# A change to a kernel

A Trainium2 kernel in raw Bass. Each change is traced through the code before it is run; then its result is given, and at the end why.

## The inputs

From the reference program:

~~~python
D_MODEL = 1024
BATCH = 1
SEQ = 256
DEPTH = 2
DEC_BATCH = 8
DEC_SEQ = 4
PAST_LEN = 2048
PAGE_SIZE = 128
N_MIXERS = 2
N_A_LAYERS = (DEPTH + 1) // 2
N_B_LAYERS = DEPTH // 2
MIX_WIDTH = D_MODEL // 2
N_MEM = 256
N_XHEADS = 4
XHEAD_DIM = (D_MODEL // 2) // N_XHEADS
XATTN_WIDTH = N_XHEADS * XHEAD_DIM
CONV_A_WIDTH = 31
CONV_B_WIDTH = 3
N_EXPERTS = 64
TOP_K = 8
N_GROUPS = 8
TOPK_GROUPS = 4
EXPERT_FF = D_MODEL // 4
SHARED_FF = EXPERT_FF
ROUTED_SCALE = 2.5
EXPERT_BLOCK = 128
LN_EPS = 1e-5
DEEPNORM_ALPHA = (2 * DEPTH) ** 0.25
DEEPNORM_BETA = (8 * DEPTH) ** -0.25
kernel_name = "interleaved_conv_memxattn_moe_step"
_drawn_inputs = setup_inputs
def setup_inputs(seed: int = 0) -> dict:
    key = jax.random.key(seed)
    ks = iter(jax.random.split(key, 40))
    def nrm(shape, scale):
        return jax.random.normal(next(ks), shape, jnp.float32) * scale
    d, c, f, e = D_MODEL, MIX_WIDTH, EXPERT_FF, N_EXPERTS
    beta = DEEPNORM_BETA
    win_a = 2 * c + XATTN_WIDTH
    win_b = 3 * c + XATTN_WIDTH
    w_kv = jnp.concatenate([nrm((DEPTH, d, XATTN_WIDTH), d ** -0.5),
                            nrm((DEPTH, d, XATTN_WIDTH), d ** -0.5 * beta)], axis=-1)
    return {
        "x_prompt": nrm((BATCH, SEQ, d), 1.0),
        "x_sample": nrm((DEC_BATCH, DEC_SEQ, d), 1.0),
        "mem_prompt": nrm((BATCH, N_MEM, d), 1.0),
        "cache_mem_k": nrm((DEPTH, DEC_BATCH, N_MEM, N_XHEADS, XHEAD_DIM), 1.0),
        "cache_mem_v": nrm((DEPTH, DEC_BATCH, N_MEM, N_XHEADS, XHEAD_DIM), beta),
        "state_conv_a": nrm((N_A_LAYERS, DEC_BATCH, CONV_A_WIDTH - 1, c), 0.5),
        "state_conv_b": nrm((N_B_LAYERS, DEC_BATCH, CONV_B_WIDTH - 1, c), 0.5),
        "w_in_a": nrm((N_A_LAYERS, d, win_a), d ** -0.5),
        "conv_a_w": nrm((N_A_LAYERS, CONV_A_WIDTH, c), CONV_A_WIDTH ** -0.5),
        "conv_a_b": nrm((N_A_LAYERS, c), 0.02),
        "norm_a_g": 1.0 + nrm((N_A_LAYERS, c), 0.02),
        "norm_a_b": nrm((N_A_LAYERS, c), 0.02),
        "w_in_b": nrm((N_B_LAYERS, d, win_b), d ** -0.5),
        "conv_b_w": nrm((N_B_LAYERS, CONV_B_WIDTH, c), CONV_B_WIDTH ** -0.5),
        "w_kv": w_kv,
        "w_out": nrm((DEPTH, c + XATTN_WIDTH, d), (c + XATTN_WIDTH) ** -0.5 * beta),
        "ln1_g": 1.0 + nrm((DEPTH, d), 0.02),
        "ln1_b": nrm((DEPTH, d), 0.02),
        "w_router": nrm((DEPTH, d, e), d ** -0.5),
        "router_bias": nrm((DEPTH, e), 0.01),
        "w_gate": nrm((DEPTH, e, d, f), d ** -0.5),
        "w_up": nrm((DEPTH, e, d, f), d ** -0.5),
        "w_down": nrm((DEPTH, e, f, d), f ** -0.5 * beta),
        "ws_gate": nrm((DEPTH, d, SHARED_FF), d ** -0.5),
        "ws_up": nrm((DEPTH, d, SHARED_FF), d ** -0.5),
        "ws_down": nrm((DEPTH, SHARED_FF, d), SHARED_FF ** -0.5 * beta),
        "ln2_g": 1.0 + nrm((DEPTH, d), 0.02),
        "ln2_b": nrm((DEPTH, d), 0.02),
    }
def setup_inputs(seed=0):
    import zlib
    import numpy as np
    out = dict(_drawn_inputs(seed))
    spreads = {}
    factors = {'norm_a_b': 2.751}
    for name, (base, spread) in spreads.items():
        noise = np.random.default_rng([zlib.crc32(name.encode()), seed]).standard_normal(out[name].shape)
        drawn = base * np.exp(spread * noise) if base else spread * noise
        out[name] = __import__('jax').numpy.asarray(drawn.astype(out[name].dtype))
    for name, factor in factors.items():
        out[name] = (out[name] * factor).astype(out[name].dtype)
    return out
~~~

## The kernel

This version passes the check below. Parts that the changes do not touch are left out, as marked.

~~~python
from contextlib import ExitStack
import concourse.bass as bass
from concourse import mybir
F32 = mybir.dt.float32
F32R = mybir.dt.float32r
BF16 = mybir.dt.bfloat16
I32 = mybir.dt.int32
ALU = mybir.AluOpType
ACT = mybir.ActivationFunctionType
AX = mybir.AxisListType
P = 128
D = 1024
C = D // P
SEQ, NB, NS = 256, 8, 4
TOK = SEQ + NB * NS
ROWS = [P, P, NB * NS]
START = [0, P, 2 * P]
T = len(ROWS)
# ... lines 19 to 21 left out
DEPTH = 2
# ... lines 23 to 26 left out
E, FF = 64, 256
GROUPS, TOP_GROUPS, ROUTED = 8, 4, 2.5
PAIRS = E // 2
WIN = 64
PASSES = -(-TOK // WIN)
# ... lines 32 to 34 left out
MIX_TILES = [13, 14]
FIRST_TILE = [0, MIX_TILES[0] + 3 * PAIRS]
NORM_ORDER = [[2, 0, 1], [0, 1, 2]]
NORM1_GROUPS = [[2, 0], [1]]
SUMS = 5
BANKS = 7
def job_list(layer):
# ... lines 42 to 44 left out
    jobs = [(("xT", t, hf), "act" if hf == 0 else "dve") for t in range(T) for hf in range(2)]
    small = [(("params",), "act")] + [(("hist", q), "dve") for q in range(2 if layer == 0 else 1)]
    if layer == 0:
        jobs += [(("g", m), "act") for m in range(4)] + small + [(("a", m), "dve") for m in range(4)]
    else:
        jobs = memory + jobs + [(("c", m), "act") for m in range(4)] + small
        jobs += [(("h", m), "dve") for m in range(4)] + [(("b", m), "act") for m in range(4)]
    jobs += [(("q", m), "act") for m in range(4)]
    if layer == 0:
        jobs += memory
    jobs += [(("newp",), "act"), (("news",), "act")]
    jobs += [(("sc", hp, t), "act") for hp in range(2) for t in range(2)]
    jobs += [(("KT", b, hp), "act") for b in range(NB) for hp in range(2)]
    jobs += [(("scs",), "act")]
    jobs += [(("PT", h), "act") for h in range(H)]
    jobs += [(("o", h), "act") for h in range(H)]
    jobs += [(("PTs",), "act"), (("os",), "act"), (("osT",), "act")]
# ... lines 62 to 68 stand in the diff
    jobs += [(("rank", t), "dve") for t in range(T)] + [(("count",), "dve")]
    return jobs
def number_jobs():
    table, count, turn = {}, {"pe": 0, "act": 0, "dve": 0}, 0
    for layer in range(DEPTH):
        holder = {}
        for name, drainer in job_list(layer):
# ... lines 76 to 79 left out
            count["pe"] += 1
            count[drainer] += 1
            table[(layer, *name)] = (bank, count["pe"], drainer, count[drainer], holder.get(bank))
# ... lines 83 to 85 left out
def build_program(nc, I, O):
    with ExitStack() as ctx:
        sem = lambda name: ctx.enter_context(nc.semaphore(name))
        sb = lambda name, shape, dt=F32: ctx.enter_context(nc.sbuf_tensor(name, shape, dt))
# ... lines 90 to 92 left out
        xT = sb("xT", [P, C, TOK])
# ... lines 94 to 99 left out
        iota_win = sb("iota_win", [P, WIN])
        iota_tok = sb("iota_tok", [P, TOK])
        valid = sb("valid", [P, T])
        tokid = sb("tokid", [P, T, 2])
        thresholds = sb("thresholds", [1, PASSES - 1])
        passes = sb("passes", [1, DEPTH], I32)
        passes_f = sb("passes_f", [1, 8])
# ... lines 107 to 140 left out
        xb = sb("xb", [P, 2, 3, C, P], BF16)
        xb2 = sb("xb2", [P, C, P], BF16)
        xb2m = sb("xb2m", [P, C, P], BF16)
        ranks = sb("ranks", [P, PAIRS + 1, 2 * T])
        gparts = sb("gparts", [P, PAIRS + 1, 6 * T], BF16)
        score = sb("score", [P, T, E])
        cand = sb("cand", [P, T, E])
        mask = sb("mask", [P, T, E])
        gates = sb("gates", [P, T, E])
        xs = sb("xs", [P, 2, C, P])
        yh = sb("yh", [P, D], F32R)
        yl = sb("yl", [P, D], F32R)
        yf = sb("yf", [P, D])
        selb = sb("selb", [P, 2, T, P], BF16)
        back = sb("back", [P, 2, TOK], F32R)
        rankc = sb("rankc", [P, 2, T, 2])
        cols = sb("cols", [P, 2, T, 8], BF16)
        slotv = sb("slotv", [P, 2, 2])
        sg = sb("sg", [P, FF])
# ... lines 160 to 165 stand in the diff
        mem_loaded = [sem(f"mem_loaded{layer}") for layer in range(DEPTH)]
        small_loaded = [sem(f"small_loaded{layer}") for layer in range(DEPTH)]
        router_loaded = [sem(f"router_loaded{layer}") for layer in range(DEPTH)]
        ln_loaded = sem("ln_loaded")
# ... lines 170 to 173 left out
        filled = sem("filled")
# ... lines 175 to 181 left out
        centred = sem("centred")
        var_ready = sem("var_ready")
        rstd_ready = sem("rstd_ready")
        ln_done = sem("ln_done")
# ... lines 186 to 194 stand in the diff
        stored = sem("stored")
        y_stored = sem("y_stored")
        hist_stored = sem("hist_stored")
        cols_ready = sem("cols_ready")
# ... lines 199 to 208 left out
        yh_done = sem("yh_done")
        yl_done = sem("yl_done")
        yf_done = sem("yf_done")
        combined = sem("combined")
# ... lines 213 to 219 stand in the diff
        def wait_norm(eng, s, q, t):
            eng.wait_ge(s, T * q + NORM_ORDER[q % 2].index(t) + 1)
        def psum_of(layer, *name):
            return ps[:, JOBS[(layer, *name)][0], :]
        def wait_filled(eng, layer, *name):
            eng.wait_ge(filled, JOBS[(layer, *name)][1])
# ... lines 226 to 231 stand in the diff
            for layer in range(DEPTH):
                g = FIRST_TILE[layer]
                for n in range(MIX_TILES[layer]):
                    uses[(g + n) % SLOTS] += 2 if n == MIX_TILES[layer] - 2 else 1
# ... lines 236 to 240 left out
        def tile_at(layer, n):
            return ring[:, (FIRST_TILE[layer] + n) % SLOTS, :]
        def wait_tile(eng, layer, n):
            g = FIRST_TILE[layer] + n
            eng.wait_ge(landed[g % SLOTS], landing[g])
        IN_PARTS = [["g", "a", "q"], ["c", "h", "b", "q"]]
        tiles = []
        for layer in range(DEPTH):
            ins = [(("in", i), (part, 3)) for i, part in enumerate(IN_PARTS[layer])]
# ... lines 250 to 254 left out
        def tile_no(layer, what, i=0):
            return [name for name, _ in tiles[layer]].index((what, i))
        def last_job(layer, n):
            return tiles[layer][n][1]
        def wait_tile_used(eng, g):
# ... lines 260 to 263 left out
            if n < MIX_TILES[layer]:
                wait_filled(eng, layer, *last_job(layer, n))
            else:
                pair, part = divmod(n - MIX_TILES[layer], 3)
                eng.wait_ge(tile_used, 2 * (PAIRS * layer + pair) + (2 if part == 2 else 1))
# ... lines 269 to 271 left out
        for layer in range(DEPTH):
# ... lines 273 to 279 left out
        def _(sp):
            sp.dma_start(x[:, 0:2, :], I["x_prompt"][0].rearrange("(t p) d -> p t d", p=P)).then_inc(x_loaded, 16)
            sp.dma_start(x[0:ROWS[2], 2, :], I["x_sample"].rearrange("b s d -> (b s) d")).then_inc(x_loaded, 16)
# ... lines 283 to 311 left out
            for layer in range(DEPTH):
                more = more_sems[layer]
                for n in range(MIX_TILES[layer]):
                    load_tile(layer, n)
                    if n == (2 if layer == 0 else 1):
                        if layer == 1:
                            sp.wait_ge(gathered, 2 * (PAIRS + 1))
# ... lines 319 to 326 left out
                for b in range(2):
                    for c in range(3):
                        wait_tile_used(sp, g0 + 3 * b + c - SLOTS)
                        load_pair(b, b, c)
                with sp.Fori(1, PAIRS // 2) as j:
                    for b in range(2):
                        for c in range(3):
                            sp.wait_ge(tile_used, 2 * PAIRS * layer + 4 * j + 2 * b - 4 + (2 if c == 2 else 1))
                            load_pair(2 * j + b, b, c)
                sp.wait_ge(passes_ready, layer + 1)
                npass = sp.value_load(passes[0:1, layer:layer + 1], min_val=1, max_val=PASSES)
                with sp.If(npass > 1):
                    sp.wait_ge(added, SUMS * PAIRS * (layer + 1))
                    with sp.Fori(1, npass) as p:
                        with sp.Fori(0, PAIRS) as k:
                            sp.wait_ge(more["added"], SUMS * PAIRS * (p - 1) + SUMS * k + 1)
                            for c in range(3):
# ... lines 344 to 350 stand in the diff
            sp.wait_ge(ln_done, T * 2 * DEPTH)
            sp.dma_start(O[1].rearrange("b s d -> (b s) d"), x[0:ROWS[2], 2, :]).then_inc(y_stored, 16)
            sp.wait_ge(y_stored, 48)
            sp.wait_ge(stored, 16 * 4 * DEPTH)
            sp.wait_ge(hist_stored, 16)
        @block.gpsimd
        def _(pool):
# ... lines 358 to 365 left out
            pool.iota(iota_win[:, :], pattern=[[1, WIN]], base=0, channel_multiplier=0,
                      allow_small_or_imprecise_dtypes=True)
            pool.iota(iota_tok[:, :], pattern=[[1, TOK]], base=1, channel_multiplier=0,
# ... lines 369 to 380 left out
            pool.affine_select(out=valid[:, 2:3], in_=valid[:, 2:3], compare_op=ALU.is_gt, fill=0.0,
                               base=ROWS[2], pattern=[[0, 1]], channel_multiplier=-1).then_inc(consts_ready, 1)
            load_norm(0)
            pool.dma_start(O[6][0, :, 0:26, :], I["state_conv_a"][0, :, 4:30, :]).then_inc(hist_stored, 16)
            for layer in range(DEPTH):
# ... lines 386 to 394 left out
                               ).then_inc(stored, 16)
                wait_drained(pool, layer, "kv", 1, 1)
                pool.dma_start(O[3][layer, 0].rearrange("(m p) h d -> p m (h d)", p=P), kv[:, :, CH:2 * CH]
# ... lines 398 to 403 stand in the diff
        @block.scalar
        def _(act):
            copy = lambda out, in_: act.activation(out, in_, ACT.Copy)
            def norm_std(q):
                act.activation(spare[:, :], eps[:, :], ACT.Sqrt)
                for t in NORM_ORDER[q % 2]:
                    wait_norm(act, var_ready, q, t)
                    act.activation(rstd[0:ROWS[t], t:t + 1], mv[0:ROWS[t], t, 1:2], ACT.Sqrt,
                                   bias=eps[0:ROWS[t], :]).then_inc(rstd_ready, 1)
            def drain(layer, *name):
                wait_filled(act, layer, *name)
                return psum_of(layer, *name)
# ... lines 416 to 434 left out
            for layer in range(DEPTH):
                more = more_sems[layer]
                done = drained["act"]
                def drain_memT():
                    for m in range(2):
                        for hf in range(2):
                            b = drain(layer, "memT", m, hf)
                            copy(memT[:, 4 * hf:4 * hf + 4, P * m:P * m + P], b.rearrange("p (c r) -> p c r", c=4)
                                 ).then_inc(done, 1)
                def drain_kv():
                    wait_filled(act, layer, "memT", 1, 1)
                    for n in range(2):
                        for m in range(2):
                            b = drain(layer, "kv", n, m)
                            copy(kv[:, m, 512 * n:512 * n + 512], b).then_inc(done, 1)
                    for hp in range(2):
                        b = drain(layer, "kT", hp)
                        copy(kT[:, 2 * hp:2 * hp + 2, :], b.rearrange("p (h q) -> p h q", h=2)).then_inc(done, 1)
                if layer == 1:
                    drain_memT()
                    norm_std(1)
                    act.wait_ge(ln_done, 6 * layer)
# ... lines 457 to 469 left out
                if layer == 1:
                    for m in range(4):
                        b = drain(layer, "b", m)
                        copy(ct[:, m, :], b[:, 0:TOK]).then_inc(done, 1)
                for m in range(4):
                    b = drain(layer, "q", m)
                    copy(qT[:, m, :], b[:, 0:TOK]).then_inc(done, 1)
# ... lines 477 to 480 left out
                b = drain(layer, "newp")
                copy(y[0:np_, 2, 0:CH], b[0:np_, :]).then_inc(done, 1)
                b = drain(layer, "news")
                copy(y[0:ns_, 2, CH:2 * CH], b[0:ns_, :]).then_inc(done, 1)
                for j, (hp, t) in enumerate([(hp, t) for hp in range(2) for t in range(2)]):
# ... lines 486 to 491 left out
                    ins.then_inc(done, 1)
                for s in range(NB):
                    for hp in range(2):
                        b = drain(layer, "KT", s, hp)
                        copy(KT[s % 2][:, 2 * hp:2 * hp + 2, :], b.rearrange("p (h q) -> p h q", h=2)
                             ).then_inc(done, 1)
                act.wait_ge(max_ready, 5 * layer + 5)
                act.activation(Ps[:, :], ps[:, BANKS, 0:MEM], ACT.Exp, bias=mx[:, 8:9], scale=SCALE,
                               accum_out=sums[:, 8:9]).then_inc(done, 1)
                for h in range(H):
                    b = drain(layer, "PT", h)
                    copy(PT[:, h, :, :], b.rearrange("p (m q) -> p m q", m=2)).then_inc(done, 1)
                for h in range(H):
                    b = drain(layer, "o", h)
                    copy(catT[:, CC + h, 0:SEQ], b[:, 0:SEQ]).then_inc(done, 1)
                b = drain(layer, "PTs")
                act.wait_ge(spread_cleared, layer + 1)
                bv = b[:, 0:2 * P].rearrange("p (g s n) -> p g s n", g=2 * H, s=NB)
                copy(spread[:, :, 0:36 * (NB - 1)].rearrange("p g (s z) -> p g s z", z=36)[:, :, :, 0:NS],
                     bv[:, :, 0:NB - 1, :])
                copy(spread[:, :, 36 * (NB - 1):MEM], bv[:, :, NB - 1, :]).then_inc(done, 1)
                b = drain(layer, "os")
                copy(PTs[:, 0, :], b[:, 0:P]).then_inc(done, 1)
                b = drain(layer, "osT")
                copy(catT[:, CC:C, SEQ:TOK], b[:, 0:P].rearrange("p (h q) -> p h q", h=H)).then_inc(done, 1)
                if layer == 0:
                    b = drain(layer, "var")
                    act.activation(sig[:, 1, :], b[:, 0:TOK], ACT.Sqrt, bias=eps[:, :], scale=1.0 / CH).then_inc(done, 1)
                if layer == 0:
                    for cc in range(CC):
                        act.wait_ge(conv_ready, cc + 1)
                        act.activation(catT[:, cc, :], ct[:, cc, :], ACT.Silu, bias=pcol[:, cc, 33:34],
                                       scale=pcol[:, cc, 32:33]).then_inc(mix_ready, 1)
                norm_std(2 * layer)
# ... lines 526 to 552 stand in the diff
                        ins = copy(xs[:, b, 4 * hf:4 * hf + 4, :].rearrange("p c s -> p (c s)"), ps[:, GATHER + hf, :])
                    ins.then_inc(xs_ready, 1)
                def round_y(k):
                    act.wait_ge(tile_used, 2 * PAIRS * layer + 2 * k + 2)
                    copy(yf[:, :], ps[:, DOWN:DOWN + 2, :].rearrange("p b n -> p (b n)")).then_inc(yf_done, 1)
                    act.wait_ge(yf_done, PAIRS * layer + k + 1)
                    copy(yh[:, :], yf[:, :]).then_inc(yh_done, 1)
                def step(k, b):
# ... lines 561 to 564 left out
                    copy(hT[:, :, :], ps[:, SMALL, 0:FF].rearrange("p (f s) -> p f s", f=2)).then_inc(hT_copied, 1)
# ... lines 566 to 574 left out
                act.wait_ge(passes_ready, layer + 1)
                npass = act.value_load(passes[0:1, layer:layer + 1], min_val=1, max_val=PASSES)
                with act.If(npass > 1):
                    with act.Fori(1, npass) as p:
                        with act.Fori(0, PAIRS) as k:
                            n = (p - 1) * PAIRS + k
                            act.wait_ge(more["gathered"], n + 1)
                            copy(xs[:, 0, :, :].rearrange("p c s -> p (c s)"),
                                 ps[:, GATHER:GATHER + 2, :].rearrange("p b n -> p (b n)")).then_inc(more["xs"], 1)
# ... lines 584 to 586 left out
                            copy(hT[:, :, :], ps[:, SMALL, 0:FF].rearrange("p (f s) -> p f s", f=2)
                                 ).then_inc(more["hTc"], 1)
                            act.wait_ge(more["down"], n + 1)
                            copy(yf[:, :], ps[:, DOWN:DOWN + 2, :].rearrange("p b n -> p (b n)")
                                 ).then_inc(more["yf"], 1)
                            act.wait_ge(more["yf"], n + 1)
                            copy(yh[:, :], yf[:, :]).then_inc(more["yh"], 1)
            norm_std(2 * DEPTH - 1)
        @block.vector
        def _(dve):
            links = [0]
            def link(ins):
                links[0] += 1
                ins.then_inc(dve_seq, 1)
                dve.wait_ge(dve_seq, links[0])
            done = drained["dve"]
            def drain(layer, *name):
                wait_filled(dve, layer, *name)
                return psum_of(layer, *name)
# ... lines 606 to 659 left out
            for layer in range(DEPTH):
# ... lines 661 to 727 left out
                drain(layer, "scs")
# ... lines 729 to 739 left out
                if layer == 0:
                    b = drain(layer, "mean")
# ... lines 742 to 744 left out
                    ins.then_inc(done, 1)
# ... lines 746 to 757 left out
                add_strips(x, x, drain(layer, "out", 2)).then_inc(done, 1)
# ... lines 759 to 762 left out
                for t, before in ((0, 2), (1, 0)):
                    for n in range(2):
                        b = drain(layer, "out", t, n)
                        xv = x[:, t, 512 * n:512 * n + 512]
                        dve.scalar_tensor_tensor(xv, xv, ALPHA, b, ALU.mult, ALU.add).then_inc(done, 1)
                        wait_drained(dve, layer, "out", t, n)
                        norm_half(x, t, n)
                        if n == 0:
# ... lines 771 to 787 stand in the diff
                wait_drained(dve, layer, "logits", NORM_ORDER[0][-1])
                dve.wait_ge(router_loaded[layer], 32)
                rbb = rb[:, :].unsqueeze(1).to_broadcast([P, T, E])
                link(dve.tensor_tensor(cand[:, :, :], score[:, :, :], rbb, ALU.add))
                for t in range(T):
                    for g in range(GROUPS):
                        ins = dve.max(top[:, t, g, :], cand[:, t, 8 * g:8 * g + 8])
                link(ins)
                link(dve.tensor_tensor(grp[:, :, 0:8], top[:, :, 0:8, 0], top[:, :, 0:8, 1], ALU.add))
                for t in range(T):
                    ins = dve.max(top[:, t, 8, :], grp[:, t, 0:8])
                link(ins)
                link(dve.memset(top[:, :, 8, TOP_GROUPS:8], -BIG))
# ... lines 801 to 803 left out
                link(ins)
                link(dve.tensor_scalar(grpr[:, :, 0:8], grpr[:, :, 0:8], BIG * 0.5, None, ALU.is_ge))
                link(dve.tensor_scalar(grp[:, :, 0:8], grpr[:, :, 0:8], BIG, -BIG, ALU.mult, ALU.add))
# ... lines 807 to 823 left out
                link(ins)
                link(dve.tensor_reduce(gsum[:, :], gates[:, :, :], AX.X, ALU.add))
                link(dve.reciprocal(gsum[:, :], gsum[:, :]))
                for t in range(T):
                    r = ROWS[t]
                    ins = dve.tensor_scalar(gates[0:r, t, :], gates[0:r, t, :], gsum[0:r, t:t + 1], ROUTED,
                                            ALU.mult, ALU.mult)
                link(ins)
                gv = gates[:, :, :].rearrange("p t (k h) -> p t k h", h=2)
                gp = gparts[:, 0:PAIRS, :].rearrange("p k (t h i) -> p t k h i", t=T, h=2)
                for i in range(3):
# ... lines 835 to 867 stand in the diff
                    dve.scalar_tensor_tensor(cand[0:r, t, :], b[0:r, 0:E], 1.0, mask[0:r, t, :], ALU.add, ALU.mult
                                             ).then_inc(done, 1)
# ... lines 870 to 891 stand in the diff
                    dve.tensor_copy(cols[:, b, :, 0:6], gparts[:, :, :].rearrange("p k f -> p (k f)")[
                        :, bass.ds(6 * T * k, 6 * T)].rearrange("p (t f) -> p t f", t=T))
                    dve.wait_ge(ready, n)
                    if shifted is not None:
                        dve.wait_ge(more["shift"], shifted)
# ... lines 897 to 900 left out
                def take_slotv(b):
                    for e in range(2):
                        dve.tensor_reduce(slotv[WIN * e:WIN * e + WIN, b, 0:1],
                                          ps[WIN * e:WIN * e + WIN, SMALL, FF + 3 * e:FF + 3 * e + 3], AX.X, ALU.add)
                    return dve.tensor_reduce(slotv[:, b, 1:2], ps[:, SMALL, FF + 6:FF + 8], AX.X, ALU.add)
# ... lines 906 to 923 left out
                def add_some(k, b, m0, m1):
                    for m in range(m0, m1):
                        dve.wait_ge(combined, SUMS * PAIRS * layer + SUMS * k + m + 1)
                        wait(dve, added, SUMS * PAIRS * layer + SUMS * k + m + 1 - SUMS)
                        add_back(m, b).then_inc(added, 1)
# ... lines 929 to 931 left out
                def select(k, b):
                    build_sel(k, b, iota_win, cols_ready, sel_built, s0 + k + 1)
                def step(k, b, first):
# ... lines 935 to 944 left out
                    dve.wait_ge(slotv_mm, s0 + k + 2)
                    take_slotv(1 - b).then_inc(slotv_ready, 1)
                    if not first:
# ... lines 948 to 953 stand in the diff
                step(0, 0, True)
                step(1, 1, False)
                with dve.Fori(1, PAIRS // 2) as j:
# ... lines 957 to 961 left out
                npass = dve.value_load(passes[0:1, layer:layer + 1], min_val=1, max_val=PASSES)
                with dve.If(npass > 1):
                    dve.wait_ge(added, SUMS * PAIRS * (layer + 1))
                    dve.tensor_copy(window[:, 0:WIN // 2], iota_win[:, 0:WIN // 2]).then_inc(more["added"], 1)
                    dve.tensor_copy(window[:, WIN // 2:], iota_win[:, WIN // 2:]).then_inc(more["shift"], 1)
                    with dve.Fori(1, npass) as p:
                        dve.wait_ge(more["shift"], p)
                        dve.tensor_scalar(window[:, :], window[:, :], float(WIN), None,
                                          ALU.add).then_inc(more["shift"], 1)
                        with dve.Fori(0, PAIRS) as k:
                            n = (p - 1) * PAIRS + k
                            build_sel(k, 0, window, more["cols"], more["sel"], n + 1, p + 1)
# ... lines 974 to 980 left out
                            dve.wait_ge(more["yh"], n + 1)
                            low_y().then_inc(more["yl"], 1)
                            for m in range(SUMS):
# ... lines 984 to 989 stand in the diff
                    norm_half(y, t, 1)
                    norm_stats(t)
                    if t > 0:
# ... lines 993 to 995 left out
        def _(pe):
            def start(layer, *name):
                bank, _, _, _, before = JOBS[(layer, *name)]
                if before is not None:
                    wait_drained(pe, *before)
                return ps[:, bank, :]
# ... lines 1002 to 1005 left out
            for layer in range(DEPTH):
# ... lines 1007 to 1009 left out
                def transpose_x(name, q, t):
                    if q >= 0:
                        wait_norm(pe, ln_done, q, t)
                    r = ROWS[t]
                    xv = x[0:r, t, :].rearrange("p (j c) -> p c j", c=C)
                    for hf in range(2):
# ... lines 1016 to 1018 left out
                        ins.then_inc(filled, 1)
# ... lines 1020 to 1027 left out
                def project_memory():
                    pe.wait_ge(mem_loaded[layer], 16)
                    for m in range(2):
                        mv_ = kv[:, m, :].rearrange("p (j c) -> p c j", c=C)
                        for hf in range(2):
# ... lines 1033 to 1035 left out
                            ins.then_inc(filled, 1)
                    wait_drained(pe, layer, "memT", 1, 1)
                    for n in range(2):
                        tn = tile_no(layer, "kv", n)
                        wait_tile(pe, layer, tn)
                        wt = tile_at(layer, tn).rearrange("p (c n) -> p c n", c=C)
# ... lines 1042 to 1074 left out
                for n, part in enumerate(IN_PARTS[layer]):
                    wait_tile(pe, layer, tile_no(layer, "in", n))
                    wt = tile_at(layer, tile_no(layer, "in", n)).rearrange("p (c n) -> p c n", c=C)
# ... lines 1078 to 1114 left out
                for s in range(NB):
                    if s % 4 == 0:
                        tn = tile_no(layer, "K", s // 4)
# ... lines 1118 to 1139 left out
                for h in range(H):
# ... lines 1141 to 1145 left out
                    ins.then_inc(filled, 1)
# ... lines 1147 to 1150 left out
                ins.then_inc(filled, 1)
                wait_drained(pe, layer, "PTs")
                b = start(layer, "os")
                for s in range(NB):
                    tn = tile_no(layer, "V", s // 4)
                    if s % 4 == 0:
                        wait_tile(pe, layer, tn)
# ... lines 1158 to 1163 left out
                ins.then_inc(filled, 1)
                wait_drained(pe, layer, "os")
                b = start(layer, "osT")
                turn(b[:, 0:P], PTs[:, 0, :], P, P).then_inc(filled, 1)
                if layer == 0:
# ... lines 1169 to 1172 left out
                    ins.then_inc(filled, 1)
                    pe.wait_ge(centred, 1)
                    b = start(layer, "var")
                    for cc in range(CC):
                        ins = pe.matmul(b[:, 0:TOK], ones[:, :], catT[:, cc, :], start=cc == 0, stop=cc == CC - 1)
                    ins.then_inc(filled, 1)
# ... lines 1179 to 1181 left out
                for n in range(2):
                    tn = tile_no(layer, "out", n)
                    wait_tile(pe, layer, tn)
                    wo.append(tile_at(layer, tn).rearrange("p (c n) -> p c n", c=C))
                strips(start(layer, "out", 2), catT, wo, C).then_inc(filled, 1)
                for t in range(2):
                    for n in range(2):
                        b = start(layer, "out", t, n)
                        for c in range(C):
# ... lines 1191 to 1196 stand in the diff
                    pe.wait_ge(router_loaded[layer], 32)
                    for t in group:
                        wait_drained(pe, layer, "x1T", t, 0)
                        wait_drained(pe, layer, "x1T", t, 1)
                        r = ROWS[t]
                        b = start(layer, "logits", t)
                        for c in range(C):
# ... lines 1204 to 1218 stand in the diff
                wait_drained(pe, layer, "sup", 1)
                strips(start(layer, "sdown", 2), qT, [wt[:, :, 512 * n:512 * n + 512] for n in range(2)], 2
                       ).then_inc(filled, 1)
                for t in range(2):
                    for n in range(2):
                        b = start(layer, "sdown", t, n)
                        for f in range(2):
                            ins = pe.matmul(b, qT[:, f, START[t]:START[t] + P], wt[:, f, 512 * n:512 * n + 512],
                                            start=f == 0, stop=f == 1)
                        ins.then_inc(filled, 1)
                pe.wait_ge(mask_ready, layer + 1)
                for t in range(T):
                    r = ROWS[t]
# ... lines 1232 to 1234 left out
                    pe.matmul(b[0:r, 0:E], tri[0:r, 0:r], mask[0:r, t, :], start=t == 0, stop=True).then_inc(filled, 1)
                b = start(layer, "count")
                for t in range(T):
                    ins = pe.matmul(b[:, 0:E], ones[:, :], mask[:, t, :], start=t == 0, stop=t == T - 1)
                ins.then_inc(filled, 1)
# ... lines 1240 to 1256 left out
                def hidden_mm(slot, b, c0, c1):
                    wt = ring[:, slot:slot + 2, :].rearrange("p u (e c f) -> p e c u f", e=2, c=C)
# ... lines 1259 to 1268 left out
                def down_mm(slot):
                    wt = ring[:, slot, :].rearrange("p (e f n) -> p e f n", e=2, f=2)
# ... lines 1271 to 1288 left out
                def gather(k, b):
# ... lines 1290 to 1293 left out
                    for hf in range(2):
                        gather_mm(b, hf).then_inc(gathered, 1)
                def combine(k, b, m0, m1):
# ... lines 1297 to 1300 left out
                    for m in range(m0, m1):
                        wait(pe, added, SUMS * PAIRS * layer + SUMS * k + m - 1)
                        combine_mm(m, b, b).then_inc(combined, 1)
# ... lines 1304 to 1306 left out
                def step(k, j, b, first):
# ... lines 1308 to 1321 left out
                    turn_hidden().then_inc(hT_done, 1)
                    if not first:
                        combine(k - 1, 1 - b, 4, SUMS)
                    pe.wait_ge(hT_copied, PAIRS * layer + k + 1)
# ... lines 1326 to 1332 stand in the diff
                step(0, 0, 0, True)
                step(1, 0, 1, False)
                with pe.Fori(1, PAIRS // 2) as j:
# ... lines 1336 to 1338 left out
                pe.wait_ge(passes_ready, layer + 1)
                npass = pe.value_load(passes[0:1, layer:layer + 1], min_val=1, max_val=PASSES)
                with pe.If(npass > 1):
                    pe.wait_ge(added, SUMS * PAIRS * (layer + 1))
                    with pe.Fori(1, npass) as p:
                        with pe.Fori(0, PAIRS) as k:
                            n = (p - 1) * PAIRS + k
                            pe.wait_ge(more["added"], SUMS * n + 1)
# ... lines 1347 to 1350 left out
                            pe.wait_ge(more["xs"], n + 1)
# ... lines 1352 to 1356 left out
                            pe.wait_ge(more["hTc"], n + 1)
                            down_mm(2).then_inc(more["down"], 1)
                            pe.wait_ge(more["yl"], n + 1)
                            pe.wait_ge(more["slots"], n + 1)
                            for m in range(SUMS):
                                pe.wait_ge(more["added"], SUMS * n + m + 1)
                                combine_mm(m, 0, 0).then_inc(more["combined"], 1)
                            pe.wait_ge(more["added"], SUMS * (n + 1) + 1)
# ... lines 1365 to 1374 left out
    arrays, ins = {}, {}
# ... lines 1376 to 1378 left out
        ins[name] = nc.dram_tensor(f"in_{name}", a.shape, mybir.dt.from_np(a.dtype), kind="ExternalInput").ap()
# ... lines 1380 to 1383 left out
~~~

## The check

Each version is built for the chip and then run in the instruction-level simulator with its race detector on. The run must end, and the outputs must be finite and agree with the reference within bounds. A version can fail by a data race, a semaphore race, a deadlock, NaN or inf, wrong values, a read of memory that it has not written, or a refusal by the build. The simulator fills memory that was never written with NaN and refuses most reads of bytes that still belong to an earlier tile. The race detector takes semaphore waits and drains, with what follows from them, as order. Queue order serves between TensorE's matmuls and transposes, except in the row-tile case below; on another engine it does not order a compute instruction's write after an earlier compute instruction's read, whatever the distance. It also counts as data races, when nothing orders them, two engines on one PSUM bank and 32-partition quadrant, reads included; two matmuls from different row tiles of one tiling mode into one bank and quadrant; and two Pool instructions in which different Q7 cores both read or both write the same 16 partitions, the cores being counted from each operand's start partition. A wait on an engine's compute instruction covers its earlier compute instructions. Most reads of SBUF or PSUM bytes last written under another tensor's name are refused, padding included.

## Change 1, to the kernel above

~~~diff
--- before.py
+++ after.py
@@ -62,7 +62,7 @@
     jobs += [(("mean",), "dve"), (("var",), "act")] if layer == 0 else []
     jobs += [(("out", 2), "dve")] + [(("out", t, n), "dve") for t in range(2) for n in range(2)]
     for group in NORM1_GROUPS:
-        jobs += [(("x1T", t, hf), "act" if hf == 0 else "dve") for t in group for hf in range(2)]
+        jobs += [(("x1T", t, hf), "act" if hf == 0 or t != 1 else "dve") for t in group for hf in range(2)]
         jobs += [(("logits", t), "act") for t in group]
     jobs += [(("sgate", f), "act") for f in range(2)] + [(("sup", f), "dve") for f in range(2)]
     jobs += [(("sdown", 2), "dve")] + [(("sdown", t, n), "dve") for t in range(2) for n in range(2)]
@@ -160,6 +160,7 @@
         hs = sb("hs", [P, FF])
         hT = sb("hT", [P, 2, P])
         window = sb("window", [P, WIN])
+        rest = [yf[:, :].rearrange("p (c j) -> p c j", c=C), xs[:, 0, :, :], xs[:, 1, :, :]]
         ps = ctx.enter_context(nc.psum_tensor("ps", [P, 8, 512], F32))
         GATHER, GU, SMALL, DOWN, COMBINE = 0, 2, 3, 4, 6
         x_loaded = sem("x_loaded")
@@ -186,9 +187,9 @@
         conv_ready = sem("conv_ready")
         mix_ready = sem("mix_ready")
         part0_ready = sem("part0_ready")
-        rest_ready = sem("rest_ready")
-        part1_ready = sem("part1_ready")
-        part2_ready = sem("part2_ready")
+        rest_ready = [sem(f"rest_ready{t}") for t in range(T)]
+        part1_ready = [sem(f"part1_ready{t}") for t in range(T)]
+        part2_ready = [sem(f"part2_ready{t}") for t in range(T)]
         mask_ready = sem("mask_ready")
         shared_h = sem("shared_h")
         passes_ready = sem("passes_ready")
@@ -213,7 +214,7 @@
         added = sem("added")
         more_sems = [{n: sem(f"more_{n}{layer}") for n in (
             "landed", "slotm", "cols", "sel", "gathered", "xs", "slotv", "slots", "gate", "up", "silu", "h", "hT",
-            "hTc", "down", "yf", "yh", "yl", "combined", "added", "shift")} for layer in range(DEPTH)]
+            "hTc", "down", "yf", "yh", "yl", "combined", "added", "shift", "done")} for layer in range(DEPTH)]
         def wait(eng, s, v):
             if not isinstance(v, int) or v > 0:
                 eng.wait_ge(s, v)
@@ -226,6 +227,17 @@
         def wait_drained(eng, layer, *name):
             _, _, drainer, n, _ = JOBS[(layer, *name)]
             eng.wait_ge(drained[drainer], n)
+        def rest_of(eng, layer, t):
+            r = ROWS[t]
+            eng.wait_ge(part0_ready, T * layer + t + 1)
+            part0 = xb[:, t, 0, :, :] if t < 2 else xb2[0:r, :, :]
+            eng.tensor_tensor(rest[t][0:r, :, :], x[0:r, t, :].rearrange("p (j c) -> p c j", c=C), part0,
+                              ALU.subtract).then_inc(rest_ready[t], 1)
+        def last_part_of(eng, layer, t):
+            r = ROWS[t]
+            eng.wait_ge(part1_ready[t], layer + 1)
+            part1, part2 = (xb[:, t, 1, :, :], xb[:, t, 2, :, :]) if t < 2 else (xb2m[0:r, :, :], xb2[64:96, :, :])
+            eng.tensor_tensor(part2, rest[t][0:r, :, :], part1, ALU.subtract).then_inc(part2_ready[t], 1)
         uses = [0] * SLOTS
         landing = {}
         def tile_plan():
@@ -344,7 +356,7 @@
                                 sp.dma_start(ring[:, c, :].rearrange("p (e n) -> p e n", e=2),
                                              experts[layer][c][bass.ds(2 * k, 2)].rearrange("e p n -> p e n")
                                              ).then_inc(more["landed"], 16)
-                    sp.wait_ge(ln_done, T * (2 * layer + 2))
+                    sp.wait_ge(more["done"], 1)
             for t in range(2):
                 wait_norm(sp, ln_done, 2 * DEPTH - 1, t)
                 sp.dma_start(O[0][0, P * t:P * t + P, :], x[:, t, :]).then_inc(y_stored, 16)
@@ -398,6 +410,10 @@
                                ).then_inc(stored, 16)
                 pool.wait_ge(ln_done, T * (2 * layer + 1))
                 load_norm(2 * layer + 1)
+                rest_of(pool, layer, 0)
+                rest_of(pool, layer, 1)
+                last_part_of(pool, layer, 0)
+                last_part_of(pool, layer, 1)
                 if layer + 1 < DEPTH:
                     pool.wait_ge(ln_done, T * (2 * layer + 2))
                     load_norm(2 * layer + 2)
@@ -526,27 +542,31 @@
                 act.wait_ge(stored, 16 * (4 * layer + 4))
                 for group in NORM1_GROUPS:
                     for t in group:
-                        b = drain(layer, "x1T", t, 0)
-                        r = ROWS[t]
-                        copy(xT[:, 0:4, START[t]:START[t] + r], b[:, 0:4 * r].rearrange("p (c r) -> p c r", c=4)
-                             ).then_inc(done, 1)
+                        for hf in range(1 if t == 1 else 2):
+                            b = drain(layer, "x1T", t, hf)
+                            r = ROWS[t]
+                            copy(xT[:, 4 * hf:4 * hf + 4, START[t]:START[t] + r],
+                                 b[:, 0:4 * r].rearrange("p (c r) -> p c r", c=4)).then_inc(done, 1)
                     for t in group:
                         b = drain(layer, "logits", t)
                         act.activation(score[0:ROWS[t], t, :], b[0:ROWS[t], 0:E], ACT.Sigmoid).then_inc(done, 1)
                 for t in range(T):
                     part0 = xb[:, t, 0, :, :] if t < 2 else xb2[0:ROWS[t], :, :]
                     copy(part0, x[0:ROWS[t], t, :].rearrange("p (j c) -> p c j", c=C)).then_inc(part0_ready, 1)
-                for t in range(T):
-                    act.wait_ge(rest_ready, T * layer + t + 1)
-                    rest = y[0:ROWS[t], t, :].rearrange("p (c j) -> p c j", c=C)
+                def second_part_of(t):
+                    act.wait_ge(rest_ready[t], layer + 1)
+                    r = ROWS[t]
                     if t < 2:
-                        copy(xb[:, t, 1, :, :], rest).then_inc(part1_ready, 1)
+                        copy(xb[:, t, 1, :, :], rest[t][:, :, :]).then_inc(part1_ready[t], 1)
                     else:
-                        copy(xb2[32:64, :, :], rest)
-                        copy(xb2m[0:32, :, :], rest).then_inc(part1_ready, 1)
+                        copy(xb2[32:64, :, :], rest[t][0:r, :, :])
+                        copy(xb2m[0:r, :, :], rest[t][0:r, :, :]).then_inc(part1_ready[t], 1)
+                second_part_of(0)
                 for f in range(2):
                     b = drain(layer, "sgate", f)
                     act.activation(sig[:, f, :], b[:, 0:TOK], ACT.Silu).then_inc(done, 1)
+                second_part_of(1)
+                second_part_of(2)
                 def copy_xs(k, b):
                     for hf in range(2):
                         act.wait_ge(gathered, 2 * ((PAIRS + 1) * layer + k) + hf + 1)
@@ -771,17 +791,16 @@
                             norm_apply(2 * layer, x, before)
                     norm_stats(t)
                 norm_apply(2 * layer, x, 1)
-                for t in NORM_ORDER[0]:
-                    b = drain(layer, "x1T", t, 1)
-                    r = ROWS[t]
-                    dve.tensor_copy(xT[:, 4:8, START[t]:START[t] + r],
-                                    b[:, 0:4 * r].rearrange("p (c r) -> p c r", c=4)).then_inc(done, 1)
+                b = drain(layer, "x1T", 1, 1)
+                dve.tensor_copy(xT[:, 4:8, START[1]:START[2]], b.rearrange("p (c r) -> p c r", c=4)).then_inc(done, 1)
                 if layer == 0:
                     dve.wait_ge(stored, 16 * 4)
                 else:
                     dve.wait_ge(stored, 16 * 8)
                 dve.memset(ranks[:, :, :], -1.0)
                 dve.memset(gparts[:, PAIRS, :], 0.0)
+                for b in range(2):
+                    dve.tensor_copy(cols[:, b, :, 6:8], tokid[:, :, :])
                 dve.memset(score[32:64, 2, :], 0.0)
                 dve.memset(score[64:128, 2, :], 0.0)
                 link(dve.memset(grp[:, :, 8:12], -BIG))
@@ -835,33 +854,19 @@
                     link(dve.tensor_copy(gp[:, :, :, :, i], gv))
                     if i < 2:
                         link(dve.tensor_tensor(gv, gv, gp[:, :, :, :, i], ALU.subtract))
-                def rest_after(t):
-                    r = ROWS[t]
-                    dve.wait_ge(part0_ready, T * layer + t + 1)
-                    part0 = xb[:, t, 0, :, :] if t < 2 else xb2[0:r, :, :]
-                    dve.tensor_tensor(y[0:r, t, :].rearrange("p (c j) -> p c j", c=C),
-                                      x[0:r, t, :].rearrange("p (j c) -> p c j", c=C), part0, ALU.subtract
-                                      ).then_inc(rest_ready, 1)
-                def part2_of(t):
-                    r = ROWS[t]
-                    dve.wait_ge(part1_ready, T * layer + t + 1)
-                    part1, part2 = (xb[:, t, 1, :, :], xb[:, t, 2, :, :]) if t < 2 else (xb2m[0:r, :, :], xb2[64:96, :, :])
-                    dve.tensor_tensor(part2, y[0:r, t, :].rearrange("p (c j) -> p c j", c=C), part1, ALU.subtract
-                                      ).then_inc(part2_ready, 1)
-                for t in range(T):
-                    rest_after(t)
-                for t in range(T):
-                    part2_of(t)
                 for f in range(2):
                     b = drain(layer, "sup", f)
                     wait_drained(dve, layer, "sgate", f)
                     dve.tensor_tensor(qT[:, f, :], b[:, 0:TOK], sig[:, f, :], ALU.mult).then_inc(done, 1)
+                rest_of(dve, layer, 2)
                 add_strips(y, x, drain(layer, "sdown", 2)).then_inc(done, 1)
                 for t in range(2):
                     for n in range(2):
                         b = drain(layer, "sdown", t, n)
                         dve.scalar_tensor_tensor(y[:, t, 512 * n:512 * n + 512], x[:, t, 512 * n:512 * n + 512],
                                                  ALPHA, b, ALU.mult, ALU.add).then_inc(done, 1)
+                    if t == 0:
+                        last_part_of(dve, layer, 2)
                 for t in range(T):
                     r = ROWS[t]
                     b = drain(layer, "rank", t)
@@ -870,22 +875,15 @@
                 wait_drained(dve, layer, "rank", T - 1)
                 for t in range(T):
                     r = ROWS[t]
-                    dve.tensor_scalar(ranks[0:r, 0:PAIRS, 2 * t:2 * t + 2], cand[0:r, t, :].rearrange("p (k h) -> p k h", h=2),
-                                      -1.0, None, ALU.add)
+                    ins = dve.tensor_scalar(ranks[0:r, 0:PAIRS, 2 * t:2 * t + 2],
+                                            cand[0:r, t, :].rearrange("p (k h) -> p k h", h=2), -1.0, None, ALU.add)
+                link(ins)
                 b = drain(layer, "count")
                 dve.tensor_reduce(passes_f[:, 0:1], b[0:1, 0:E], AX.X, ALU.max).then_inc(done, 1)
-                wait_drained(dve, layer, "count")
-                link(dve.tensor_scalar(passes_f[:, 1:PASSES], thresholds[:, :], passes_f[:, 0:1], None, ALU.is_lt))
-                link(dve.tensor_reduce(passes_f[:, 6:7], passes_f[:, 1:PASSES], AX.X, ALU.add))
-                dve.tensor_scalar(passes[:, layer:layer + 1], passes_f[:, 6:7], 1.0, None, ALU.add
-                                  ).then_inc(passes_ready, 1)
-                dve.wait_ge(passes_ready, layer + 1)
                 for i in (1, 2):
                     ins = dve.tensor_copy(ranks[32 * i:32 * i + 32, :, 4:6], ranks[0:32, :, 4:6])
                 link(ins)
                 s0 = (PAIRS + 1) * layer
-                for b in range(2):
-                    dve.tensor_copy(cols[:, b, :, 6:8], tokid[:, :, :])
                 def build_sel(k, b, iota, ready, built, n, shifted=None):
                     dve.tensor_copy(rankc[:, b, :, :], ranks[:, :, :].rearrange("p k f -> p (k f)")[
                         :, bass.ds(2 * T * k, 2 * T)].rearrange("p (t f) -> p t f", t=T)).then_inc(ready, 1)
@@ -948,6 +946,12 @@
                         add_some(k - 1, 1 - b, 3, SUMS)
                     slots_of(k + 1, 1 - b)
                 select(0, 0)
+                wait_drained(dve, layer, "count")
+                link(dve.tensor_scalar(passes_f[:, 1:PASSES], thresholds[:, :], passes_f[:, 0:1], None, ALU.is_lt))
+                link(dve.tensor_reduce(passes_f[:, 6:7], passes_f[:, 1:PASSES], AX.X, ALU.add))
+                dve.tensor_scalar(passes[:, layer:layer + 1], passes_f[:, 6:7], 1.0, None, ALU.add
+                                  ).then_inc(passes_ready, 1)
+                dve.wait_ge(passes_ready, layer + 1)
                 dve.wait_ge(slotv_mm, s0 + 1)
                 take_slotv(0).then_inc(slotv_ready, 1)
                 slots_of(0, 0)
@@ -984,6 +988,7 @@
                                 dve.wait_ge(more["combined"], SUMS * n + m + 1)
                                 add_back(m, 0).then_inc(more["added"], 1)
                             dve.wait_ge(more["added"], SUMS * (n + 1) + 1)
+                    dve.tensor_copy(window[:, :], iota_win[:, :]).then_inc(more["done"], 1)
                 dve.wait_ge(added, SUMS * PAIRS * (layer + 1))
                 for t in range(T):
                     norm_half(y, t, 0)
@@ -1191,6 +1196,13 @@
                             ins = pe.matmul(b, catT[:, c, START[t]:START[t] + P], wo[n][:, c, :],
                                             start=c == 0, stop=c == C - 1)
                         ins.then_inc(filled, 1)
+                def shared_mm(part, f, q):
+                    wt = tile_at(layer, tile_no(layer, "sgu"))[:, 2048 * (part == "sup"):][:, 0:2048].rearrange(
+                        "p (c j f) -> p c f j", c=C, f=2)
+                    for c in range(C):
+                        ins = pe.matmul(psum_of(layer, part, f)[:, q], wt[:, c, f, :], xT[:, c, q],
+                                        start=c == 0, stop=c == C - 1)
+                    return ins
                 for group in NORM1_GROUPS:
                     for t in group:
                         transpose_x("x1T", 2 * layer, t)
@@ -1204,15 +1216,16 @@
                             ins = pe.matmul(b[0:r, 0:E], xT[:, c, START[t]:START[t] + r], wr[:, c, :],
                                             start=c == 0, stop=c == C - 1)
                         ins.then_inc(filled, 1)
-                tn = tile_no(layer, "sgu")
-                wait_tile(pe, layer, tn)
-                for i, part in enumerate(["sgate", "sup"]):
-                    wt = tile_at(layer, tn)[:, 2048 * i:2048 * i + 2048].rearrange("p (c j f) -> p c f j", c=C, f=2)
-                    for f in range(2):
-                        b = start(layer, part, f)
-                        for c in range(C):
-                            ins = pe.matmul(b[:, 0:TOK], wt[:, c, f, :], xT[:, c, :], start=c == 0, stop=c == C - 1)
-                        ins.then_inc(filled, 1)
+                    if group == NORM1_GROUPS[0]:
+                        wait_tile(pe, layer, tile_no(layer, "sgu"))
+                        for f in range(2):
+                            start(layer, "sgate", f)
+                            shared_mm("sgate", f, slice(0, P))
+                for f in range(2):
+                    shared_mm("sgate", f, slice(P, TOK)).then_inc(filled, 1)
+                for f in range(2):
+                    start(layer, "sup", f)
+                    shared_mm("sup", f, slice(0, TOK)).then_inc(filled, 1)
                 tn = tile_no(layer, "sd")
                 wait_tile(pe, layer, tn)
                 wt = tile_at(layer, tn)[:, 0:2048].rearrange("p (f n) -> p f n", f=2)
@@ -1326,7 +1339,7 @@
                     arrived(2, k, j, b)
                     down_mm((g0 + 3 * b + 2) % SLOTS).then_inc(tile_used, 1)
                 for t in range(T):
-                    pe.wait_ge(part2_ready, T * layer + t + 1)
+                    pe.wait_ge(part2_ready[t], layer + 1)
                 wait_drained(pe, layer, "count")
                 wait_drained(pe, layer, "sgate", 1)
                 gather(0, 0)
~~~

### Trace

1. Hunks in the diff's order.
- `job_list`: `x1T` half 1 of t=2 and t=0 moves from "dve" to "act", so the drain counts shift.
- `rest` is three views, over `yf`, `xs[:,0]` and `xs[:,1]`.
- `rest_ready`, `part1_ready`, `part2_ready` become one semaphore per t; `more["done"]` is new.
- `rest_of` and `last_part_of` are new helpers. Pool runs t=0,1 and DVE runs t=2.
- SP waits on `more["done"]` instead of `ln_done`.
- ACT drains more x1T halves, and the second parts surround the sgate drain.
- DVE drains only x1T(1,1); the `cols[...,6:8]` copies come earlier.
- DVE's old rest and part2 loops go; `passes` is computed after `select(0,0)`.
- DVE copies `window` and increments `more["done"]`.
- PE opens sgate on columns 0:128 between the groups and closes it on 128:288.
- PE waits `part2_ready[t]` at layer + 1.

2. Do the drain counts still match the code? The ACT jobs now run x1T(2,0), (2,1), (0,0), (0,1), logits 2, logits 0, x1T(1,0), logits 1. The code's `for hf in range(1 if t == 1 else 2)` issues the same order over groups [2,0] and [1]. DVE has only x1T(1,1), and its single `tensor_copy` takes 512 columns as 4 x 128 into `xT[:, 4:8, 128:256]`. For t=2 the ACT copy takes 4 x 32 columns. PE's `wait_drained` reads the same table. The counts agree.

3. Could the early sgate meet a live bank? The bank rule itself is in left-out lines. With a rotation over `BANKS = 7`, counting from x1T(2,0) as 0: x1T(2,1) 1, x1T(0,0) 2, x1T(0,1) 3, logits 4 and 5, x1T(1,0) 6, x1T(1,1) 0, logits 1 on 1, sgate on 2 and 3, sup on 4 and 5. The early `start(layer, "sgate", f)` waits for its table predecessor, x1T(0,0) or x1T(0,1), already drained before logits 0. The group-1 jobs between use 6, 0 and 1, so nothing lands in banks 2 and 3 while sgate is half done. In any case `start` waits on `JOBS`' own predecessor.

4. Does the second `start=c == 0` damage columns 0:128? It clears the written bits of the whole bank. The Trainium skill's PSUM page says that only bits are cleared, not data, and the first column group has already ended its eight-step sum. Nothing accumulates onto columns 0:128 again. Columns 128:288 are overwritten, then summed. TOK is 288, within 512. The values survive.

5. Is `filled` still in job order? The early halves carry no increment. After logits 1, the two late halves increment for sgate 0 and 1, then sup 0 and 1. ACT thus reads sgate after all its matmuls. The early half reads `xT[:, c, 0:128]`, whose two drains were waited for t=0; the late half needs t=2 (group 0) and t=1 (group 1), both waited. The weight slice is 0:2048 or 2048:4096, as before. `wait_tile` for sgu comes earlier, before group 1's transposes; could SP be stuck behind those? Its load depends on a tile SLOTS before it, whose last job belongs to an earlier phase. The tile order list is left out, but nothing printed makes it depend on group 1.

6. Who holds `yf` and `xs` when Pool writes them? In layer 0 nobody has used them under these names, and Pool writes them only after `ln_done` at 3. In layer 1 Pool has passed `ln_done` at T*(2*layer+1) = 9, a DVE event after every layer-0 `combined`, so PE's reads of `xs` and DVE's reads of `yf` lie behind it; `part0_ready` 4 and 5 cover ACT's own writes and reads. DVE's write of `xs[0:32,1]` waits for `part0_ready` 6 and follows the same events. No stale access is left there.

7. Can the expert loop overwrite `rest` too early? ACT reads `xs[:,0]` in `second_part_of(1)` and later writes it in `copy_xs(0,0)`; engine order alone does not serve. The chain is: copy increments `part1_ready[1]`, Pool waits and increments `part2_ready[1]`, PE waits all three, gathers, increments `gathered`, ACT waits. For t=2 the second copy's increment covers the first copy, and DVE carries the chain. `yf` goes through t=0 likewise, and Pool's own reads precede the part2 increment. The loop closes the hazard.

8. Are the Pool operands legal? All are SBUF, start at partition 0 and cover 128 partitions, so each core stays on its own 16. The fp32 and bf16 inputs feed an elementwise subtract, and Pool's reread of `rest[0]` sits behind `part1_ready[0]`, which follows `rest_ready[0]`. On DVE, t=2 reads `rest[2][0:32]` and `xb2m[0:32]`, both in quadrant 0, so the skill's VectorE warning about SBUF inputs in different quadrants does not bite; only the output starts at 64.

9. Can the new waits form a cycle? ACT `second_part_of(0)` needs Pool, which needs `ln_done`, kv drained, and part0, all earlier. ACT drains sgate; DVE takes sup after that; DVE then does `rest_of(2)`; ACT makes part 1 of t=2; DVE resumes with sdown t=0 and `last_part_of(2)`. PE's sdown banks need only the x1T, logits and sgate drains that precede them, and its matmuls the sup drain for `qT`. Pool's rest and part2 work waits directly on no DVE semaphore after `ln_done`; through ACT and PE it needs DVE's x1T(1,1) copy, which waits on nothing of that work. The graph has no loop.

10. Semaphore values: every per-t semaphore gets one increment per layer from one engine and is waited at layer + 1. `part0_ready` is waited at 1, 2 and 3, then 4, 5 and 6, all from ACT. `more["done"]` is incremented once, under the same `npass > 1` that SP tests. DVE's copy comes after its wait on the last `more["added"]`, SUMS*(n+1)+1, so PE's final ring reads and all window readers are behind it; SP may then reload the ring.

11. Moved DVE work: `link(ins)` now stands between the `ranks` writes and the quadrant copies that read them, replacing the cover of the removed early `wait_drained(count)`. That wait still precedes the read of `passes_f[:,0:1]`. `passes_ready` is waited by the other engines only before the extra passes, and PE's gather needs only count drained, so the delay blocks nothing. `y` is no longer written before sdown; the `stored` wait stays ahead of it.

12. The earlier read of `tokid`: Pool writes it, and DVE's own wait on `consts_ready` is in left-out lines. The printed final Pool constant increments `consts_ready`, and by this point DVE is behind many PE and ACT stages, but the exact link cannot be shown. In layer 1 the rewrite of `cols` follows all `combined` waits; readers come after later DVE increments.

13. Weighing: no fault is certain on the printed lines. The riskiest new access is the reuse of `xs` and `yf` as `rest`, closed by `pe.wait_ge(part2_ready[t], layer + 1)` before `gather(0, 0)`. The residual doubt is a race over `tokid` or a hidden bank rule. The forecast is that the version passes.

Verdict before the run: it passes the check (chance of passing: 85 in 100).

### Result

The version passed the check.

## Why change 1 passed

A near version failed with a data race:

~~~text
RaceCondition: Single-core race (core 0)
READ(ranks) without proper synchronization with prior op WRITE(ranks) which is DVE instruction #423, but this READ is only synchronized with DVE instructions through #420.
Prior Instruction I-1820 : DVE TensorScalarPtr out=[dt.float32@ranks_set+4:[[198, 32], [6, 32], [1, 2]]] in=[dt.float32@cand_set+128:[[192, 32], [1, 64]], -1] op0=AluOpType.add reverse0=False op1=AluOpType.bypass reverse1=False apply_transpose=False is_tensor_scalar_addr=False is_scalar_tensor_tensor=False is_tensor_tensor_scan=False negate_second_output=False 
[cut]
~~~

From that version to this one (the hunks that bear on the fault; 4 others are left out):

~~~diff
--- before.py
+++ after.py
@@ -875,6 +876,7 @@
                 for t in range(T):
                     r = ROWS[t]
-                    dve.tensor_scalar(ranks[0:r, 0:PAIRS, 2 * t:2 * t + 2], cand[0:r, t, :].rearrange("p (k h) -> p k h", h=2),
-                                      -1.0, None, ALU.add)
+                    ins = dve.tensor_scalar(ranks[0:r, 0:PAIRS, 2 * t:2 * t + 2],
+                                            cand[0:r, t, :].rearrange("p (k h) -> p k h", h=2), -1.0, None, ALU.add)
+                link(ins)
                 b = drain(layer, "count")
                 dve.tensor_reduce(passes_f[:, 0:1], b[0:1, 0:E], AX.X, ALU.max).then_inc(done, 1)
~~~

The tightest place is the block that fills `ranks`. DVE writes `ranks[0:r, 0:PAIRS, 2 * t:2 * t + 2]`, then copies `ranks[0:32, :, 4:6]` to other partitions. The kernel before the change put `wait_drained(dve, layer, "count")`, two `link` calls and `dve.wait_ge(passes_ready, layer + 1)` between them. A wait on a later DVE instruction covers the earlier ones, so the writes were ordered.

This change moves those waits, with the computation of `passes`, behind `select(0, 0)`. Only the new `link(ins)` after the `ranks` loop then orders the read.

The near version lacked that line and raced. Its prior write is `ranks_set+4` on 32 partitions from `cand_set+128`, which is t=2. The reader is cut from the message; likely it is the `dve.tensor_copy` out of `ranks[0:32, :, 4:6]`, synchronized only through #420 against write #423.

The rule is the checker's, borne out by the message: queue order is not order on DVE. The Vector engine page agrees, since its drain does not make a same-engine read-after-write safe. No chip run was made.

Against the expert loop's later writes, the reuse of `yf` and `xs` holds through `pe.wait_ge(part2_ready[t], layer + 1)` before `gather(0, 0)`.

The trace in hindsight. The forecast was right. Step 11 decided it: it named the new `link(ins)` as replacing the cover of the removed `wait_drained`. The final step ranked the `yf` and `xs` reuse as the riskiest access; the run shows no fault there, and the near version's fault lay at `ranks` instead.

Two statements in step 11 are false. One is "`y` is no longer written before sdown": only the write of the rest into `y` is gone, and ACT still writes `y` before sdown in the `newp` and `news` copies, such as `copy(y[0:np_, 2, 0:CH], b[0:np_, :])`. The other is "PE's gather needs only count drained". The printed lines before `gather(0, 0)` also wait on all three `part2_ready[t]` and on `wait_drained(pe, layer, "sgate", 1)`; none of these depends on `passes_ready`, so its conclusion stands.

Step 3 rested on a guessed bank rotation, step 5 on the unprinted tile order, and step 12 on an unprinted DVE wait for `tokid`. The pass settles these for the simulator, not for a chip.

To carry over. When a block holding a wait is moved later, list the same-engine reads left behind that relied on that wait for earlier writes, and find the line that now orders each on VectorE.
